# A change to a kernel

A Trainium2 kernel in Tile. Each change is traced through the code before it is run; then its result is given, and at the end why.

## The inputs

From the reference program:

~~~python
D_MODEL = 1024
BATCH = 1
SEQ = 1024
DEPTH = 1
N_MIXERS = 2
EPS = 1e-6
GLA_HEADS = 4
GLA_DK = D_MODEL // 2 // GLA_HEADS
GLA_DV = D_MODEL // GLA_HEADS
GLA_GATE_RANK = 16
GLA_GATE_TAU = 16.0
GLA_CHUNK = 64
GLA_IN = 2 * GLA_HEADS * GLA_DK + GLA_HEADS * GLA_DV + GLA_GATE_RANK + GLA_HEADS * GLA_DV
MLA_HEADS = 8
MLA_NOPE = 128
MLA_ROPE = 64
MLA_V = D_MODEL // MLA_HEADS
MLA_Q_LORA = D_MODEL // 4
MLA_KV_LORA = D_MODEL // 8
MLA_IN = MLA_Q_LORA + MLA_KV_LORA + MLA_ROPE
MLA_SCALE = (MLA_NOPE + MLA_ROPE) ** -0.5
ROPE_THETA = 10000.0
Q_BLOCK = 128
MOE_GROUPS = 8
MOE_PER_GROUP = 8
MOE_EXPERTS = MOE_GROUPS * MOE_PER_GROUP
MOE_TOPK = 2
MOE_FF = D_MODEL // 4
MOE_BLOCK = 128
CHUNK = 64
D_MIX = D_MODEL
SSD_WIDTH = D_MIX // 2
ATTN_WIDTH = D_MIX - SSD_WIDTH
SSD_HEAD_DIM = 64
SSD_HEADS = SSD_WIDTH // SSD_HEAD_DIM
SSD_GROUPS = 2
SSD_HPG = SSD_HEADS // SSD_GROUPS
SSD_STATE = 128
SSD_CONV = 4
SSD_CHUNK = CHUNK
ATTN_HEAD_DIM = 64
LEFT_CHUNKS = 8
def setup_inputs(seed=0):
    out = dict(first_inputs(seed))
    for name, value in second_inputs(seed + 1).items():
        if name != "x":
            out[name + "_2"] = value
    return out
def setup_inputs(seed=0):
    import zlib
    import numpy as np
    out = dict(_drawn_inputs(seed))
    spreads = {}
    factors = {'norm_mix_w_2': 2.916,
     'ssd_conv_b_2': 8.0,
     'd_skip_2': 23.2,
     'ssd_norm_w_2': 3.731,
     'rel_bias_2': 3.55,
     'norm_ffn_w_2': 2.987}
    for name, (base, spread) in spreads.items():
        noise = np.random.default_rng([zlib.crc32(name.encode()), seed]).standard_normal(out[name].shape)
        drawn = base * np.exp(spread * noise) if base else spread * noise
        out[name] = __import__('jax').numpy.asarray(drawn.astype(out[name].dtype))
    for name, factor in factors.items():
        out[name] = (out[name] * factor).astype(out[name].dtype)
    return out
~~~

## The kernel

This version passes the check below. Parts that the changes do not touch are left out, as marked.

~~~python
import itertools
from contextlib import ExitStack
import concourse.bass as bass
import concourse.tile as tile
from concourse import mybir
from concourse._compat import with_exitstack
F32 = mybir.dt.float32
F32R = mybir.dt.float32r
BF16 = mybir.dt.bfloat16
I32 = mybir.dt.int32
U32 = mybir.dt.uint32
ACT = mybir.ActivationFunctionType
ALU = mybir.AluOpType
AX = mybir.AxisListType
PSUM = bass.MemoryType.PSUM
DRAM = bass.MemoryType.DRAM
# ... lines 17 to 23 stand in the diff
    return bass.AP(tensor=ap.tensor, offset=ap.offset, ap=[[0, parts], [1, n]])
def interleave(main, *others):
    acc = [0.0] * len(others)
    live = [True] * len(others)
    for _ in main:
        for i, (g, rate) in enumerate(others):
            acc[i] += rate
            while live[i] and acc[i] >= 1.0:
                acc[i] -= 1.0
                try:
                    next(g)
                except StopIteration:
                    live[i] = False
    for i, (g, _) in enumerate(others):
        if live[i]:
            for _ in g:
                pass
def drain(g):
    for _ in g:
        pass
class Ring:
    def __init__(self, pool, bufs=1):
        self.pool, self.bufs, self.n = pool, bufs, {}
    def tile(self, shape, dt, name, tag=None, bufs=None):
        tag = tag or name
        b = bufs or self.bufs
        i = self.n.get(tag, 0)
        self.n[tag] = i + 1
        return self.pool.tile(shape, dt, name=name, tag=f"{tag}_{i % b}", bufs=1)
class Slots:
    N = 7
    def __init__(self, k):
        self.k = k
        self.of = list(range(self.N))
        for g in range(29):
            self.of += self.of[2 * g:2 * g + 2][::-1 if g in (1, 4, 7) else 1]
        self.early, self.rest = ExitStack(), ExitStack()
    def open_early(self):
        g = self.early.enter_context(self.k.tc.tile_pool(name="m_g", bufs=1, reuse_waits="tile"))
        self.xg = g.tile([128, D], F32, name="xg0")
        self.k.nc.gpsimd.memset(self.xg, 0.0)
        self.p0 = self.early.enter_context(self.k.tc.tile_pool(name="m_e", bufs=1, reuse_waits="tile"))
    def open_rest(self):
        self.ps = [self.rest.enter_context(self.k.tc.tile_pool(name=f"m_w{i}", bufs=1, side="right",
                                                               reuse_waits="tile")) for i in range(1, self.N)]
    def w13(self, i):
        return self.pool(i).tile([128, 8, 512], F32, name="w13", tag=f"w13_{i}", bufs=1)
    def w2(self, i):
        return self.pool(i).tile([128, 2, D], F32, name="w2", tag=f"w2_{i}", bufs=1)
    def pool(self, i):
        return self.ps[i - 1] if i else self.p0
class Kernel:
    def __init__(self, ctx, tc):
        self.tc, self.nc = tc, tc.nc
        self.const = ctx.enter_context(tc.tile_pool(name="const", bufs=1))
        self.dram = ctx.enter_context(tc.tile_pool(name="dram", bufs=1, space=DRAM))
        nc = self.nc
        c = self.const
        self.zero = c.tile([128, 128], F32, name="zero")
        nc.gpsimd.memset(self.zero, 0.0)
        self.ident = c.tile([128, 128], F32, name="ident")
        nc.gpsimd.affine_select(out=self.ident, in_=self.zero, pattern=[[-1, 128]],
                                compare_op=ALU.not_equal, fill=1.0, base=0, channel_multiplier=1)
        self.sm = Ring(ctx.enter_context(tc.tile_pool(name="sm", bufs=1)), 4)
        self.mhalf = c.tile([128, 1], F32, name="mhalf")
        nc.gpsimd.memset(self.mhalf, -0.5)
        self.one = c.tile([128, 1], F32, name="one")
        nc.gpsimd.memset(self.one, 1.0)
    def transpose(self, out, src):
        n = src.shape[0]
        self.nc.tensor.transpose(out, src, self.ident[0:n, 0:n])
    def hi_lo(self, hi, lo, src, lo_eng=None):
        nc = self.nc
        nc.scalar.copy(out=hi, in_=src)
        (lo_eng or nc.vector).tensor_tensor(out=lo, in0=src, in1=hi.bitcast(F32), op=ALU.subtract)
# ... lines 99 to 107 left out
def phase_gla(k, x, attn_norm, w_in, w_gate, b_gate, out_norm, w_o, ffn_norm, w_group, w_expert,
              cvec, w_ada, b_ada, x1_d, h2_d, mod_d, keep, slots, load_13, load_2):
    tc, nc = k.tc, k.nc
    V, S, G_ = nc.vector, nc.scalar, nc.gpsimd
# ... lines 112 to 114 left out
    with top:
# ... lines 116 to 190 left out
        def projV_tile(ws, vt, t):
            ps = pp.tile([128, 512], F32, name="pj", tag="pj")[:, 0:256]
            sl = slice(t * 128, t * 128 + 128)
            for kk in range(8):
                w = ws[kk // 4]
                cs = slice((kk % 4) * 256, (kk % 4) * 256 + 256)
# ... lines 197 to 201 left out
            S.copy(out=vt[:, t, :], in_=ps)
        v0 = hd.tile([128, NT, 256], F32, name="vt", tag="vt")
        wv0 = []
        def tile_in(t):
# ... lines 206 to 225 left out
            sl = slice(t * 128, (t + 1) * 128)
# ... lines 227 to 232 left out
            for _ in range(8):
# ... lines 234 to 237 left out
        def projT(w, evac):
            for half in range(2):
                ps = pp.tile([128, 512], F32, name="pj", tag="pj")
                sl = slice(half * 512, half * 512 + 512)
                for kk in range(8):
                    cs = slice(kk * 128, kk * 128 + 128)
# ... lines 244 to 250 left out
        def alr():
            w = hd.tile([128, 8, 2, 16], F32R, name="walr")
            k.hi_lo(w[:, :, 0, :], w[:, :, 1, :], walr_r)
            for half in range(2):
                ps = pp.tile([128, 512], F32, name="pj", tag="pj")[0:32, :]
                sl = slice(half * 512, half * 512 + 512)
# ... lines 257 to 260 left out
                S.copy(out=alrT[:, sl], in_=ps)
        heads = {}
        def along(h):
# ... lines 264 to 266 left out
            for half in range(2):
                sl = slice(half * 512, half * 512 + 512)
# ... lines 269 to 322 left out
        def core(h, s):
            st = heads[h]
            sl = slice(s * 128, s * 128 + 128)
            s0 = slice(s * 128, s * 128 + 64)
            s1 = slice(s * 128 + 64, s * 128 + 128)
# ... lines 328 to 336 left out
            S.copy(out=a[0:64, 64:128], in_=A[0:64, 128:192])
            if s < 7:
                ks = hd.tile([128, 128], F32, name="ks", tag="ks", bufs=2)
                S.copy(out=ks, in_=A[:, 192:320])
# ... lines 341 to 343 left out
            if s < 7:
                nc.tensor.matmul(dS, ks, vt[:, s, :], start=True, stop=True, skip_group_check=True)
            if s > 0:
                nc.tensor.matmul(o, st["e3"][:, sl], st["S"], start=True, stop=False, skip_group_check=True)
            nc.tensor.matmul(o, a, vt[:, s, :], start=(s == 0), stop=True, skip_group_check=True)
            yield
            if s < 7:
                Sn = hd.tile([128, 256], F32, name="S", tag="S", bufs=2)
# ... lines 352 to 354 left out
                    V.scalar_tensor_tensor(out=Sn, in0=st["S"], scalar=st["dec"][:, s:s + 1], in1=dS, op0=ALU.mult,
                                           op1=ALU.add)
# ... lines 357 to 370 left out
        def copy_to(dst):
            return lambda ps, sl: S.copy(out=dst[:, sl], in_=ps)
        def prep(h, wq):
# ... lines 374 to 384 left out
            for i, _ in enumerate(projT(wr0, copy_to(st["r"][:, 0, :]))):
# ... lines 386 to 389 left out
            for i, _ in enumerate(projT(wr1, copy_to(st["r"][:, 1, :]))):
# ... lines 391 to 438 left out
        for i, _ in enumerate(pipeline(tile_in, NT)):
# ... lines 440 to 447 left out
        for _ in prep(0, wq):
# ... lines 449 to 452 left out
        for h in range(1, 4):
# ... lines 454 to 465 left out
            for t in range(NT):
                for i, _ in enumerate(projV_tile(st["next"], st["v"], t)):
# ... lines 468 to 475 left out
        wo = [wq] + [whl.tile([128, 2, 1024], F32R, name="whl", tag="whl") for _ in range(2)]
# ... lines 477 to 485 left out
        def mm_o(t):
            ot = ohl.pop(t)
            for half in range(2):
                ps = pp.tile([128, 512], F32, name="pj", tag="pj")
                cs = slice(half * 512, half * 512 + 512)
# ... lines 491 to 497 left out
        for kk in range(1, 8):
# ... lines 499 to 505 left out
        for _ in range(8):
# ... lines 507 to 517 left out
        def tail(t):
            sl = slice(t * 128, t * 128 + 128)
# ... lines 520 to 538 left out
            S.copy(out=hT2[:, 0:4, :], in_=pss[0])
# ... lines 540 to 545 left out
            S.copy(out=route.L[:, t, :], in_=lg)
# ... lines 547 to 552 left out
        w0 = slots.w13(0), slots.w2(0)
        for t in range(NT):
            for i, _ in enumerate(first if t == 0 else mm_o(t)):
# ... lines 556 to 575 left out
        for _ in pend:
# ... lines 577 to 581 left out
class Router:
    def __init__(self, k, wop, bx, psum, keep):
        self.k, self.wop, self.bx, self.keep = k, wop, bx, keep
        nc = k.nc
        self.psum = psum
# ... lines 587 to 596 left out
        self.g8 = iota("g8", [8], [[GCAP, 8]])
# ... lines 598 to 600 left out
        nc.gpsimd.tensor_scalar(out=r, in0=r, scalar1=GCAP - 128.5, scalar2=65536.0, op0=ALU.is_gt, op1=ALU.mult)
# ... lines 602 to 612 left out
    def batch(self, t0, t1):
        k, nc, bx = self.k, self.k.nc, self.bx
        V = nc.vector
# ... lines 616 to 632 left out
        V.tensor_reduce(out=gm, in_=g, axis=AX.X, op=ALU.max)
        gd = new("gd", 8)
        V.tensor_tensor(out=gd, in0=g, in1=b8(gm), op=ALU.subtract)
# ... lines 636 to 642 left out
        V.tensor_tensor(out=el3, in0=self.L[:, t0:t1, 8:72].rearrange("p n (g j) -> p n g j", g=8),
                        in1=goh.unsqueeze(3).to_broadcast([128, n, 8, 8]), op=ALU.mult)
        el = new("el", 8)
        V.tensor_reduce(out=el, in_=el3.rearrange("p n g j -> p n j g"), axis=AX.X, op=ALU.add)
        em = new("em")
        V.tensor_reduce(out=em, in_=el, axis=AX.X, op=ALU.max)
        p = new("p", 8)
        V.tensor_tensor(out=p, in0=el, in1=b8(em), op=ALU.subtract)
# ... lines 651 to 653 left out
        V.tensor_reduce(out=gs, in_=gd, axis=AX.X, op=ALU.add)
        es = new("es")
        V.tensor_reduce(out=es, in_=p, axis=AX.X, op=ALU.add)
        V.reciprocal(out=es, in_=es)
        V.tensor_tensor(out=p, in0=p, in1=b8(es), op=ALU.mult)
        yield
        m = new("m12", 2)
        V.tensor_reduce(out=m[:, :, 0], in_=p, axis=AX.X, op=ALU.max)
        oh1 = first_max(p, m[:, :, 0], "a")
        yield
        V.scalar_tensor_tensor(out=p, in0=oh1, scalar=-4.0, in1=p, op0=ALU.mult, op1=ALU.add)
        V.tensor_reduce(out=m[:, :, 1], in_=p, axis=AX.X, op=ALU.max)
# ... lines 666 to 674 left out
        V.tensor_tensor(out=self.M[:, t0:t1, 0:64], in0=Ek[0], in1=Ek[1], op=ALU.add)
        yield
        ps = new("ps")
        V.tensor_tensor(out=ps, in0=m[:, :, 0], in1=m[:, :, 1], op=ALU.add)
        V.tensor_tensor(out=ps, in0=ps, in1=gs, op=ALU.mult)
        V.reciprocal(out=ps, in_=ps)
        V.tensor_tensor(out=F[:, :, 3:5], in0=m, in1=ps.unsqueeze(2).to_broadcast([128, n, 2]), op=ALU.mult)
# ... lines 682 to 698 left out
        V.tensor_tensor(out=g8, in0=rk[:, :, 64:72], in1=goh, op=ALU.mult)
        V.tensor_reduce(out=gr, in_=g8, axis=AX.X, op=ALU.add)
# ... lines 701 to 704 left out
        V.tensor_scalar(out=ov, in0=pos, scalar1=ECAP - 0.5, scalar2=4096.0, op0=ALU.is_gt, op1=ALU.mult)
        V.tensor_tensor(out=low, in0=low, in1=pos, op=ALU.add)
        V.tensor_tensor(out=F[:, :, 1:3], in0=low, in1=ov, op=ALU.add)
        gm = new("gm2")
        V.tensor_scalar(out=gm, in0=gr, scalar1=-128.0, scalar2=None, op0=ALU.add)
        rhs = new("rhs", 5, 8)
        V.tensor_tensor(out=rhs, in0=F.unsqueeze(3).to_broadcast([128, n, 5, 8]),
                        in1=goh.unsqueeze(2).to_broadcast([128, n, 5, 8]), op=ALU.mult)
        last = None
        for t in range(t0, t1 + 1):
# ... lines 715 to 721 left out
            for i, oh in enumerate(last or ()):
                nc.tensor.matmul(self.tbl[:, i * 40:i * 40 + 40], oh, rhs[:, t - 1 - t0].rearrange("p f g -> p (f g)"),
                                 start=(t == 1 and i == 0), stop=(t == NT and i == 1), skip_group_check=True)
# ... lines 725 to 729 left out
        V.tensor_tensor(out=goh, in0=goh, in1=self.g8.unsqueeze(1).to_broadcast([128, n, 8]), op=ALU.mult)
        V.tensor_reduce(out=gm, in_=goh, axis=AX.X, op=ALU.add)
        V.tensor_tensor(out=gm, in0=gm, in1=gr, op=ALU.add)
        far = new("far")
        V.tensor_scalar(out=far, in0=gr, scalar1=GCAP - 0.5, scalar2=4096.0, op0=ALU.is_gt, op1=ALU.mult)
        V.tensor_tensor(out=gm, in0=gm, in1=far, op=ALU.add)
        V.tensor_scalar(out=self.keep["slot"][:, t0:t1], in0=gm, scalar1=8.0 * GCAP, scalar2=None, op0=ALU.min)
    def finish(self):
        nc, bx, keep = self.k.nc, self.bx, self.keep
        V = nc.vector
# ... lines 740 to 743 left out
        V.tensor_scalar(out=keep["xr1"], in0=f, scalar1=2.0, scalar2=self.hoff, op0=ALU.mult, op1=ALU.add)
        for q in range(4):
            V.tensor_scalar(out=keep["cq"][:, q], in0=tab[:, :, 1:3, :], scalar1=-1.0 - 128.0 * q, scalar2=None,
                            op0=ALU.add)
        V.tensor_copy(keep["sg"], tab[:, :, 3:5, :])
    def count(self):
        nc, keep = self.k.nc, self.keep
        cnt = self.psum.tile([128, 72], F32, name="cnt", tag="rk")
        for t in range(NT):
            nc.tensor.matmul(cnt, self.ones, self.M[:, t, :], start=(t == 0), stop=(t == NT - 1))
        c = self.bx.tile([128, 72], F32, name="cntk", bufs=1)
        nc.scalar.copy(out=c, in_=cnt)
        nc.gpsimd.tensor_scalar(out=c[:, 0:64], in0=c[:, 0:64], scalar1=float(GCAP - ECAP), scalar2=None, op0=ALU.add)
        m = self.bx.tile([128, 1], F32, name="cntm")
        nc.vector.tensor_reduce(out=m, in_=c, axis=AX.X, op=ALU.max)
        nc.vector.tensor_copy(keep["most"], m)
def tok_rows(nc, pool, tok1, n, xrow, tag):
    e = pool.tile([128, n], F32, name="tble" + tag)
    nc.vector.tensor_scalar(out=e, in0=tok1, scalar1=0.5, scalar2=65536.0, op0=ALU.is_lt, op1=ALU.mult)
    nc.vector.scalar_tensor_tensor(out=e, in0=tok1, scalar=-1.0, in1=e, op0=ALU.add, op1=ALU.add)
    nc.vector.tensor_copy(xrow, e)
    return e
def make_keep(ctx, k):
    c = ctx.enter_context(k.tc.tile_pool(name="keep", bufs=1, side="right"))
    return dict(
        pos=c.tile([128, NT, 2], F32, name="pos"), gr=c.tile([128, NT], F32, name="gr"),
        F=c.tile([128, NT, 5], F32, name="F"), E=c.tile([128, NT, 2, 64], BF16, name="Eall"),
        sg=c.tile([128, 2, 2, 8], F32, name="sgate"), cq=c.tile([128, 4, 2, 2, 8], F32, name="cq"),
        most=c.tile([128, 1], I32, name="most"), xrow=c.tile([128, 8], I32, name="xrow"),
        xr1=c.tile([128, 8], I32, name="xr1"),
        slot=k.const.tile([128, NT], I32, name="slot"))
def expert_loads(k, w1, w3, w2):
    nc = k.nc
    def row(w, e):
        return w[e] if isinstance(e, int) else w[bass.ds(e, 1)].rearrange("o a b -> (o a) b")
    def load_13(e, w, parts=1):
        n = 8 // parts
        for k0 in range(0, 8, n):
            for c0, src in ((0, w1), (256, w3)):
                nc.sync.dma_start(out=w[:, k0:k0 + n, c0:c0 + 256],
                                  in_=row(src, e).rearrange("(p k) f -> p k f", k=8)[:, k0:k0 + n, :])
    def load_2(e, w):
        nc.sync.dma_start(out=w, in_=row(w2, e).rearrange("(p k) d -> p k d", k=2))
    return load_13, load_2
def phase_moe(k, h2_d, x1_d, y_d, keep, slots, load_13, load_2, w0):
    tc, nc = k.tc, k.nc
    V, S, G = nc.vector, nc.scalar, nc.gpsimd
    with ExitStack() as ctx:
        E = ctx.enter_context
        def pool(name, n, **kw):
            return Ring(E(tc.tile_pool(name=name, bufs=1, reuse_waits="tile", **kw)), n)
        slots.open_rest()
        sp = pool("m_s", 1)
        php = pool("m_ph", 1, space=PSUM)
        pyp = pool("m_py", 3, space=PSUM)
        ptp = pool("m_pt", 2, space=PSUM)
        phd = pool("m_phd", 1, space=PSUM)
        w13, w2 = {0: w0[0]}, {0: w0[1]}
        def get_13(*es):
            for e in es:
                w13[e] = slots.w13(slots.of[e])
                load_13(e, w13[e], 2 if e == 63 else 1)
        def get_2(*es):
            for e in es:
                w2[e] = slots.w2(slots.of[e])
                load_2(e, w2[e])
        get_13(1)
        get_2(1)
        i128 = sp.tile([128, 128], F32, name="mi128")
        G.iota(i128, pattern=[[1, 128]], base=0, channel_multiplier=0, allow_small_or_imprecise_dtypes=True)
        def at(rows):
            return bass.IndirectOffsetOnAxis(ap=rows.bitcast(U32), axis=0)
        def gather(dst, src, rows, n=T):
            G.indirect_dma_start(out=dst, out_offset=None, in_=src, in_offset=at(rows), bounds_check=n - 1,
                                 oob_is_err=False)
# ... lines 819 to 830 stand in the diff
            hid = sp.tile([128, 2, 128], F32, name="hid")
            V.tensor_tensor(out=hid[0:n].rearrange("s k p -> s p k"), in0=sg[0:n].rearrange("s (p k) -> s p k", k=2),
                            in1=h[0:n, 256:512].rearrange("s (p k) -> s p k", k=2), op=ALU.mult)
            return hid[0:n]
        def down_t(hid):
            n = hid.shape[0]
            ps = phd.tile([128, 2, 128], F32, name="mhd", tag="mhd")
            for j in range(2):
                k.transpose(ps[:, j, 0:n], hid[:, j, :])
            hT = sp.tile([128, 2, 128], F32, name="hidT")
            V.tensor_copy(hT[:, :, 0:n], ps[:, :, 0:n])
            return hT
        def down(hT, *ws):
            n = 64 * len(ws)
            y = sp.tile([128, D], F32, name="my")
            for half, copy in ((0, S.copy), (1, V.tensor_copy)):
                cs = slice(half * 512, half * 512 + 512)
                ps = pyp.tile([128, 512], F32, name="mpy", tag="mpy")
                for kk in range(2):
                    for c, w in enumerate(ws):
                        nc.tensor.matmul(ps[c * 64:c * 64 + 64, :], hT[:, kk, c * 64:c * 64 + 64], w[:, kk, cs],
                                         start=(kk == 0), stop=(kk == 1), skip_group_check=True)
                copy(y[0:n, cs], ps[0:n])
                yield y[0:n]
        NP = 32
        for e in (2, 4):
            get_13(e, e + 1)
            get_2(e, e + 1)
# ... lines 859 to 865 stand in the diff
            G.affine_select(out=tri, in_=ones, pattern=[[1, 128]], compare_op=ALU.is_gt, fill=0.0, base=0,
                            channel_multiplier=-1)
            ok = ov.tile([128, NT, 2], F32, name="ook")
            V.tensor_scalar(out=ok, in0=keep["pos"], scalar1=ECAP - 0.5, scalar2=None, op0=ALU.is_gt)
            far = ov.tile([128, NT], F32, name="ofar")
            V.tensor_scalar(out=far, in0=keep["gr"], scalar1=GCAP - 0.5, scalar2=None, op0=ALU.is_gt)
            V.tensor_tensor(out=ok, in0=ok, in1=far.unsqueeze(2).to_broadcast([128, NT, 2]), op=ALU.max)
            M = ov.tile([128, NT, 64], BF16, name="oM")
            j64 = sp.tile([128, 4, 64], F32, name="oj64", tag="hid")
            for t in range(NT):
                for c in range(2):
                    V.tensor_scalar(out=j64[:, c, :], in0=keep["E"][:, t, c, :], scalar1=ok[:, t, c:c + 1], scalar2=None,
                                    op0=ALU.mult)
                V.tensor_tensor(out=M[:, t, :], in0=j64[:, 0, :], in1=j64[:, 1, :], op=ALU.add)
            ps = pyp.tile([128, 512], F32, name="ocnt", tag="mpy")
            for t in range(NT):
                nc.tensor.matmul(ps[:, 0:64], ones, M[:, t, :], start=(t == 0), stop=(t == NT - 1))
            blk = ov.tile([128, 64], F32, name="oblk")
            bi = ov.tile([128, 64], I32, name="obi")
            V.tensor_scalar(out=bi, in0=ps[:, 0:64], scalar1=63.0, scalar2=None, op0=ALU.add)
            V.tensor_single_scalar(out=bi, in_=bi, scalar=6, op=ALU.logical_shift_right)
            V.tensor_copy(blk, bi)
            one = ov.tile([128, 64], F32, name="oone")
            V.memset(one, 1.0)
            cum = ov.tile([128, 64], F32, name="ocum")
            V.tensor_tensor_scan(out=cum, data0=one, data1=blk, initial=0.0, op0=ALU.mult, op1=ALU.add)
            base = one
            V.tensor_tensor(out=base, in0=cum, in1=blk, op=ALU.subtract)
            V.tensor_scalar(out=base, in0=base, scalar1=64.0, scalar2=None, op0=ALU.mult)
            i32 = ov.tile([128, NB], F32, name="oi32")
            G.iota(i32, pattern=[[1, NB]], base=0, channel_multiplier=0, allow_small_or_imprecise_dtypes=True)
            eb = ov.tile([128, NB], F32, name="oeb")
            for j in range(0, NB, 4):
                V.tensor_tensor(out=j64, in0=cum.unsqueeze(1).to_broadcast([128, 4, 64]),
                                in1=i32[:, j:j + 4].unsqueeze(2).to_broadcast([128, 4, 64]), op=ALU.is_le)
                V.tensor_reduce(out=eb[:, j:j + 4], in_=j64, axis=AX.X, op=ALU.add)
            ebi = ov.tile([128, NB], I32, name="oebi")
            V.tensor_scalar(out=ebi, in0=eb, scalar1=63.0, scalar2=None, op0=ALU.min)
            sl = ov.tile([128, NT, 2], F32, name="osl")
            for t in range(NT):
                ps = pyp.tile([128, 512], F32, name="ork", tag="mpy")
                for s_ in range(t):
                    nc.tensor.matmul(ps[:, 0:64], ones, M[:, s_, :], start=(s_ == 0), stop=False)
                nc.tensor.matmul(ps[:, 0:64], tri, M[:, t, :], start=(t == 0), stop=True)
                V.tensor_tensor(out=j64[:, 2, :], in0=ps[:, 0:64], in1=base, op=ALU.add)
                for c in range(2):
                    V.tensor_tensor(out=j64[:, c, :], in0=keep["E"][:, t, c, :], in1=j64[:, 2, :], op=ALU.mult)
                    V.tensor_reduce(out=sl[:, t, c:c + 1], in_=j64[:, c, :], axis=AX.X, op=ALU.add)
            V.tensor_tensor(out=sl, in0=sl, in1=ok, op=ALU.mult)
            si = ov.tile([128, 2, NT, 2], I32, name="osi")
            V.tensor_copy(si[:, 0], sl)
            V.tensor_single_scalar(out=si[:, 1], in_=si[:, 0], scalar=6, op=ALU.logical_shift_right)
            V.tensor_single_scalar(out=si[:, 0], in_=si[:, 0], scalar=63, op=ALU.bitwise_and)
            lo = ov.tile([128, NT, 2], F32, name="olo")
            hi = ov.tile([128, NT, 2], F32, name="ohi")
            V.tensor_copy(lo, si[:, 0])
            V.tensor_copy(hi, si[:, 1])
            tbl = php.tile([128, 512], F32, name="otbl", tag="mh")[:, 0:2 * NB]
            for c in range(2):
                for t in range(NT):
                    oh = sp.tile([128, 256], F32, name="ooh", tag="sg")[:, 0:128]
                    V.tensor_scalar(out=oh, in0=i128, scalar1=lo[:, t, c:c + 1], scalar2=None, op0=ALU.is_equal)
                    rhs = ov.tile([128, 2 * NB], F32, name="orhs")
                    V.tensor_scalar(out=rhs[:, 0:NB], in0=i32, scalar1=hi[:, t, c:c + 1], scalar2=ok[:, t, c:c + 1],
                                    op0=ALU.is_equal, op1=ALU.mult)
                    V.tensor_scalar(out=rhs[:, NB:2 * NB], in0=rhs[:, 0:NB], scalar1=keep["F"][:, t, 3 + c:4 + c],
                                    scalar2=None, op0=ALU.mult)
                    V.tensor_scalar(out=rhs[:, 0:NB], in0=rhs[:, 0:NB], scalar1=keep["F"][:, t, 0:1], scalar2=None,
                                    op0=ALU.mult)
                    nc.tensor.matmul(tbl, oh, rhs, start=(c == 0 and t == 0), stop=(c == 1 and t == NT - 1))
            og = ov.tile([128, 2 * NB], F32, name="ogate")
            V.tensor_copy(og, tbl)
            ox = ov.tile([128, NB], I32, name="oxrow")
            tok_rows(nc, ov, og[:, 0:NB], NB, ox, "o")
            wa, wb = slots.w13(6), slots.w2(6)
            x = ov.tile([64, D], F32, name="ox")
            V.memset(x, 0.0)
            for j in range(NB):
                e = nc.sync.value_load(ebi[0:1, j:j + 1], min_val=0, max_val=63)
# ... lines 945 to 958 stand in the diff
                scatter(x1_d, xa, ox[0:64, j:j + 1])
        yp = pool("m_y", 1)
        x0 = [slots.xg, yp.tile([128, D], F32, name="xg1")]
        x1 = [yp.tile([128, 512], F32, name=f"xh{i}") for i in range(2)]
        Y0, Y1 = yp.tile([128, D], F32, name="Y0"), yp.tile([128, 512], F32, name="Y1")
        N1 = GCAP - 128
        def gather_group(g):
            b = g % 2
            gather(x0[b], h2_d, keep["xrow"][:, g:g + 1])
            gather(x1[b][0:64 + N1], h2_d.rearrange("t (h c) -> (t h) c", h=2), keep["xr1"][0:64 + N1, g:g + 1], 2 * T)
        def write_group(g):
            r = g * GCAP
            S.dma_start(out=y_d[r:r + 128, :], in_=Y0)
            for half in range(2):
                S.dma_start(out=y_d[r + 128:r + GCAP, half * 512:half * 512 + 512], in_=Y1[half * 64:half * 64 + N1])
        def masks(p):
            g, q = divmod(p, 4)
            s = sp.tile([128, 2, 128], F32, name="Ms", bufs=2)
            w = sp.tile([128, 2, 128], F32, name="Mw")
            for i in range(2):
                c1, c2 = (keep["cq"][:, q, i, c, g:g + 1] for c in range(2))
                g1, g2 = (keep["sg"][:, i, c, g:g + 1] for c in range(2))
                a = sp.tile([128, 128], F32, name="Ma")
                V.tensor_scalar(out=a, in0=i128, scalar1=c1, scalar2=None, op0=ALU.is_equal)
                V.scalar_tensor_tensor(out=s[:, i, :], in0=i128, scalar=c2, in1=a, op0=ALU.is_equal, op1=ALU.add)
                V.tensor_scalar(out=w[:, i, :], in0=i128, scalar1=c2, scalar2=g2, op0=ALU.is_equal, op1=ALU.mult)
                V.scalar_tensor_tensor(out=w[:, i, :], in0=a, scalar=g1, in1=w[:, i, :], op0=ALU.mult, op1=ALU.add)
# ... lines 986 to 1003 stand in the diff
            k.transpose(ps[:, 0:128], w[:, 0, :])
            k.transpose(ps[:, 128:192], w[0:64, 1, :])
            wT = sp.tile([128, 192], F32, name="MwT", bufs=2)
            S.copy(out=wT, in_=ps)
            return wT
        def rows_out(p, wT, y):
            first = p % 4 == 0
            def into(out, ps, copy):
                if first:
                    copy(out, ps)
                else:
                    V.tensor_tensor(out=out, in0=ps, in1=out, op=ALU.add)
            for half in range(2):
                cs = slice(half * 512, half * 512 + 512)
                ps = pyp.tile([128, 512], F32, name="mpy", tag="mpy")
                nc.tensor.matmul(ps, wT[:, 0:128], y[:, cs], start=True, stop=True)
                into(Y0[:, cs], ps, (S.copy, V.tensor_copy)[half])
            ps = pyp.tile([128, 512], F32, name="mpy", tag="mpy")
            for half in range(2):
                nc.tensor.matmul(ps[half * 64:half * 64 + 64], wT[:, 128:192], y[:, half * 512:half * 512 + 512],
                                 start=True, stop=True, skip_group_check=True)
# ... lines 1025 to 1030 stand in the diff
        gather_group(0)
        gather_group(1)
        S.activation(out=k.sm.tile([128, 1], F32, name="ready", bufs=1), in_=k.one, func=ACT.Silu)
        get_13(6)
        get_2(6)
        def pair(d, q):
            return d.pop(2 * q), d.pop(2 * q + 1)
        m = masks(0)
        wT, ys, hid = {}, {}, None
        for p in range(NP):
# ... lines 1041 to 1049 stand in the diff
                m = masks(p + 1)
            if p % 4 == 3 and p // 4 + 2 < 8:
                gather_group(p // 4 + 2)
            if p:
                d = down(hT, *pair(w2, p - 1))
                ys[p - 1] = next(d)
                if p == NP - 1:
                    hT = down_t(hid)
                drain(d)
                get_2(*(e for e in (2 * p + 5, 2 * p + 6) if e < 64))
        rows_out(NP - 2, wT.pop(NP - 2), ys.pop(NP - 2))
        y = list(down(hT, *pair(w2, NP - 1)))[-1]
        rows_out(NP - 1, wT.pop(NP - 1), y)
def pipeline(make, n, every=1, front=False):
    live, started, tick = [], 0, 0
    while started < n or live:
        new = started < n and tick % every == 0
        if new:
            live.append(make(started))
            started += 1
        for g in live[-1:] + live[:-1] if front and new else list(live):
            try:
                next(g)
            except StopIteration:
                live.remove(g)
        tick += 1
        yield
def phase_two(k, p, x1_d, y_d, slot, mod_d, xr_d, out):
    tc, nc = k.tc, k.nc
    V, S, G = nc.vector, nc.scalar, nc.gpsimd
    top = ExitStack()
    def pool(stack, name, n, side="left", **kw):
        return Ring(stack.enter_context(tc.tile_pool(name=name, bufs=1, side=side, reuse_waits="tile", **kw)), n)
    with top:
        sm = pool(top, "c_sm", 4)
        ck = pool(top, "c_k", 1, "right")
        raw = pool(top, "c_raw", 3, "right")
        mix = top.enter_context(ExitStack())
        x0s, h1s, sds = ExitStack(), ExitStack(), ExitStack()
        h_d = k.dram.tile([128, 8, T], F32, name="h_d")
        act_d = k.dram.tile([22 * 128, T], F32, name="act_d")
        with ExitStack() as mixer:
            yp = pool(top, "c_y", 1, "right")
            whp = pool(top, "c_whl", 1, "right")
            WH = whp.tile([128, 4, 2, 1024], F32R, name="whl2", tag="whl2")
            wn = itertools.count(2)
            rh = ExitStack()
            hp = pool(rh, "c_h", 1, "right")
            hT = hp.tile([128, 2, 8, T], F32R, name="hT2")
            halves = (slice(0, 512), slice(512, 1024))
            split_eng = [None]
            def wraw(src_ap, kn, r=None):
                r = raw.tile([128, 1024], F32, name="wraw2", tag="wraw2") if r is None else r
                nc.sync.dma_start(out=r.rearrange("p (k c) -> p k c", k=kn), in_=src_ap)
                return r
            def wtile(src_ap, kn):
                return wsplit2(wraw(src_ap, kn))
            def wsplit2(r):
                w = WH[:, next(wn) % 4]
                k.hi_lo(w[:, 0, :], w[:, 1, :], r, split_eng[0])
                return w
            w_in = p["w_in"]
            def wcols(c0, tile=wtile):
                return tile(w_in[:, c0:c0 + 128].rearrange("(k p) c -> p k c", p=128), 8)
            def wrows(c0, k0):
                return wtile(w_in[k0 * 128:(k0 + 4) * 128, c0:c0 + 256].rearrange("(k p) c -> p k c", p=128), 4)
            def wrows512(c0, k0, tile=wtile):
                return tile(w_in[k0 * 128:(k0 + 2) * 128, c0:c0 + 512].rearrange("(k p) c -> p k c", p=128), 2)
            def projT(pd, w, evac):
                for half in range(2):
                    ps = pd.tile([128, 512], F32, name="pj2", tag="pj2")
                    sl = slice(half * 512, half * 512 + 512)
                    for kk in range(8):
                        cs = slice(kk * 128, kk * 128 + 128)
# ... lines 1124 to 1131 left out
            with ExitStack() as att:
# ... lines 1133 to 1136 left out
                with ExitStack() as nrm:
# ... lines 1138 to 1146 left out
                    def row(t):
                        if t < NT:
                            G.indirect_dma_start(out=xs[t], out_offset=None, in_=y_d,
                                                 in_offset=bass.IndirectOffsetOnAxis(ap=slot[:, t:t + 1].bitcast(U32),
                                                                                     axis=0),
                                                 bounds_check=8 * GCAP, oob_is_err=False, compute_op=ALU.add)
                    def spread(i):
                        for half, copy in ((0, S.copy), (1, V.tensor_copy)):
                            cs = slice(half * 512, half * 512 + 512)
                            ps = ptr.tile([128, 512], F32, name="prow", tag="ptrn")
                            nc.tensor.matmul(ps, ones[0:1, :], rows[0:1, i, cs], start=True, stop=True)
                            copy(rows[:, i, cs], ps)
# ... lines 1159 to 1178 left out
                    def tile_norm(t):
# ... lines 1180 to 1200 left out
                        for cs in halves if t == 0 else (slice(0, D),):
# ... lines 1202 to 1208 left out
                        sl = slice(t * 128, t * 128 + 128)
                        for half in range(2):
# ... lines 1211 to 1214 left out
                            ks = slice(half * 4, half * 4 + 4)
# ... lines 1216 to 1220 left out
                        for kk in range(8):
                            w = wv[kk // 2]
                            cs = slice((kk % 2) * 512, (kk % 2) * 512 + 512)
# ... lines 1224 to 1229 left out
                        S.copy(out=v[:, t, :], in_=ps)
# ... lines 1231 to 1233 left out
                    for _ in range(2):
# ... lines 1235 to 1259 left out
                rev = bass.AP(tensor=R.tensor, offset=R.offset + 256, ap=[list(R.ap[0]), [-1, 256]])
# ... lines 1261 to 1270 left out
                def qk_proj(hp_, w0, box):
                    q = b1.tile([128, T], F32, name="q2", tag="q2")
                    kt = b1.tile([128, T], F32, name="k2", tag="k2")
                    def evq(ps, sl):
                        src = bass.AP(tensor=ps.tensor, offset=ps.offset + 127,
                                      ap=[list(ps.ap[0]), [128, 4], [-1, 128]])
# ... lines 1277 to 1283 left out
                    yield from projT(pd, wk, lambda ps, sl: S.copy(out=kt[:, sl], in_=ps))
                    box["qk"] = (q, kt, pair_bias(hp_))
                def attend(hp_, q, kt, bias):
                    def unit(i):
                        nk = min(i + 1, 5)
                        return nk, nk * 128, (i + 1 - nk) * 128, slice(i * 128, i * 128 + 128)
# ... lines 1290 to 1314 left out
                    def soft2(i, st):
                        n = unit(i)[1]
                        for sc, sume, _ in st:
                            V.reciprocal(out=sume, in_=sume)
                        for sc, sume, _ in st:
                            V.tensor_scalar(out=sc[:, 0:n], in0=sc[:, 0:n], scalar1=sume, scalar2=None, op0=ALU.mult)
                    def value(i, st, between):
# ... lines 1322 to 1324 left out
                        for g0 in range(0, m, 4):
# ... lines 1326 to 1330 left out
                            (V.tensor_copy if g0 == 4 else S.copy)(out=PT[:, g0:g0 + gn, :], in_=pt[:, 0:gn, :])
# ... lines 1332 to 1339 left out
                        for j in range(nk):
                            for e in range(2):
                                c0 = hp_ * 128 + e * 64
                                nc.tensor.matmul(po[64 * e:64 * e + 64, :], v[:, k0 // 128 + j, c0:c0 + 64],
                                                 PT[:, e * nk + j, :], start=(j == 0), stop=(j == nk - 1),
                                                 skip_group_check=True)
# ... lines 1346 to 1348 left out
                        src = bass.AP(tensor=po.tensor, offset=po.offset + 127, ap=[list(po.ap[0]), [-1, 128]])
# ... lines 1350 to 1368 left out
                def z_proj():
                    for c0 in (0, 256):
                        ws = box["wz"]
                        for t in range(NT):
# ... lines 1373 to 1375 left out
                            sl = slice(t * 128, t * 128 + 128)
                            for kk in range(8):
                                w = ws[kk // 4]
                                cs = slice((kk % 4) * 256, (kk % 4) * 256 + 256)
# ... lines 1380 to 1384 left out
                            S.copy(out=z[:, t, c0:c0 + 256], in_=ps)
# ... lines 1386 to 1415 left out
            xT = (pool(x0s, "c_x0", 1).tile([128, 8, 512], F32, name="xbcT0"), x1t)
# ... lines 1417 to 1436 left out
            with ExitStack() as cv:
# ... lines 1438 to 1456 left out
                for half in range(2):
                    ps = pd.tile([128, 512], F32, name="pj3", tag="pj2")[0:16, :]
                    sl = slice(half * 512, half * 512 + 512)
# ... lines 1460 to 1463 left out
                    S.copy(out=dT[:, sl], in_=ps)
                def conv_tile(c):
                    u = cp.tile([128, T + 3], F32, name="u4", tag="u4")
                    G.memset(u[:, 0:3], 0.0)
                    o = [xT[i][:, c, :] for i in range(2)]
                    def evac(ps, sl):
                        S.activation(out=o[sl.start // 512], in_=ps, func=ACT.Identity, scale=cw[:, 3, c:c + 1],
                                     bias=cb[:, c:c + 1])
                        S.copy(out=u[:, 3 + sl.start:3 + sl.stop], in_=ps)
# ... lines 1473 to 1512 left out
                for c in range(8):
# ... lines 1514 to 1526 left out
                    for i, _ in enumerate(projT(pd, w, ev)):
# ... lines 1528 to 1568 left out
            with sds as sd:
# ... lines 1570 to 1591 left out
                def tile_ssd(t):
                    nonlocal st
                    sl = slice(t * 128, t * 128 + 128)
                    hs4 = slice(t % 4 * 128, t % 4 * 128 + 128)
                    xh = xT[t // 4]
# ... lines 1597 to 1607 left out
                    S.copy(out=xs, in_=px.rearrange("p a b -> p (a b)"))
# ... lines 1609 to 1613 left out
                    S.copy(out=Bt, in_=pb[:, 0:2, :])
# ... lines 1615 to 1633 left out
                    py = p1.tile([128, 512], F32, name="py", tag="py")
                    for h in range(8):
                        hs = slice(h * 64, h * 64 + 64)
                        if h % 2 == 0:
                            nc.tensor.matmul(py[:, h * 64:h * 64 + 128], xh[:, h // 2, hs4], dskip[:, h // 2, :],
                                             start=True, stop=False, skip_group_check=True)
                        nc.tensor.matmul(py[:, hs], L[:, h, :], X[:, hs], start=False, stop=True, skip_group_check=True)
# ... lines 1641 to 1691 left out
                    for half in range(2):
# ... lines 1693 to 1696 left out
                        for j in range(4):
                            kk = half * 4 + j
                            hs = slice(kk * 128, kk * 128 + 128)
# ... lines 1700 to 1721 left out
                def up_half(n, half, ps):
                    c, b = order[n], n % 2
                    for kk in range(8):
                        cs = slice(kk * 128, kk * 128 + 128)
# ... lines 1726 to 1731 left out
                    S.copy(out=U[b][:, 2 + half * 512:514 + half * 512], in_=ps)
# ... lines 1733 to 1739 left out
                for i, _ in enumerate(pl):
# ... lines 1741 to 1774 left out
                    if i > 18:
                        for _ in range(2):
                            next(fill, None)
                drain(fill)
        with ExitStack() as ff:
# ... lines 1780 to 1871 left out
            def product(n):
# ... lines 1873 to 1877 left out
                for kk in range(4):
                    cs = slice(kk * 128, kk * 128 + 128)
                    nc.tensor.matmul(ps, w[:, 0, cs], hi[:, kk, :], start=(kk == 0 and q in (1, 6, 7, 5)), stop=False,
                                     skip_group_check=True)
                    nc.tensor.matmul(ps, w[:, 0, cs], lo[:, kk, :], start=False, stop=False, skip_group_check=True)
                    nc.tensor.matmul(ps, w[:, 1, cs], hi[:, kk, :], start=False, stop=(kk == 3), skip_group_check=True)
# ... lines 1884 to 1887 left out
            def post(n):
                j, q = n // 7 + 2, ORDER[n % 7]
                if q == 1:
                    S.copy(out=X1, in_=psum[j, "A"])
# ... lines 1892 to 1897 left out
                elif q == 2:
                    acts[j] = act_tile(j)
                    scale(acts[j][:, 0:512], psum[j, "A"], j)
                    S.copy(out=Ug[:, 2:514], in_=psum[j, "A"])
# ... lines 1902 to 1972 left out
            def take(q, n0, into, kk):
                for i in range(n0):
# ... lines 1975 to 2032 left out
            def dmm(i, t):
                q, kk = steps[i]
                a, w = parts[i]
                ps, ts = tiles4[q][t], slice(t * 128, t * 128 + 128)
                nc.tensor.matmul(ps, a[:, 0, ts], w[:, 0, :], start=(kk == 0 and q != 3), stop=False,
                                 skip_group_check=True)
                nc.tensor.matmul(ps, a[:, 0, ts], w[:, 1, :], start=False, stop=False, skip_group_check=True)
                nc.tensor.matmul(ps, a[:, 1, ts], w[:, 0, :], start=False, stop=(kk == 10), skip_group_check=True)
            def evac(q, u):
                if q == 2:
                    S.copy(out=XA[u], in_=tiles4[1][u])
                elif q == 7:
                    add(O11[u], tiles4[2][u], XA[u])
                elif q == 6:
                    S.copy(out=XB[u], in_=tiles4[7][u])
# ... lines 2048 to 2066 left out
            def normed(t, pair, ss, first=False):
# ... lines 2068 to 2071 left out
                for c in (1, 0):
                    if first and c == 0:
                        S.mul(out=pair[c], in_=pair[c], mul=s1)
                    else:
                        V.scalar_tensor_tensor(out=pair[c], in0=pair[c], scalar=s1, in1=fin[c], op0=ALU.mult,
                                               op1=ALU.mult)
                    nc.sync.dma_start(out=out[t * 128:(t + 1) * 128, halves[c]], in_=pair[c])
# ... lines 2079 to 2108 left out
            for n in range(NP):
                j, pos = n // 7 + 2, n % 7
                for _ in range(2):
# ... lines 2112 to 2114 left out
                if n == NP - 5:
# ... lines 2116 to 2118 left out
                    stage += [x[:, m, :] for x in [raw.tile([128, 2, 512], F32, name="wraw2", tag="wraw2")
                                                   for _ in range(3)] for m in range(2)]
# ... lines 2121 to 2155 left out
            for i, (q, kk) in enumerate(steps[:N - 4]):
# ... lines 2157 to 2194 left out
                if kk == 0 and q != 3:
                    tiles4[q] = [pu() for _ in range(4)]
# ... lines 2197 to 2233 left out
def two_blocks(ctx, tc: tile.TileContext, a, out):
# ... lines 2235 to 2242 left out
    y_d = d.tile([8 * GCAP + 1, D], F32, name="y_d")
    k.nc.sync.dma_start(out=y_d[8 * GCAP:8 * GCAP + 1, :].rearrange("o (a b) -> (o a) b", b=128), in_=k.zero[0:8, :])
# ... lines 2245 to 2255 left out
def kernel(**inputs):
# ... lines 2257 to 2263 left out
    for name in _INS + list(_TWO.values()):
# ... lines 2265 to 2275 left out
~~~

## The check

Each version is built for the chip and then run in the instruction-level simulator with its race detector on. The run must end, and the outputs must be finite and agree with the reference within bounds. A version can fail by a data race, a semaphore race, a deadlock, NaN or inf, wrong values, a read of memory that it has not written, or a refusal by the build. The simulator fills memory that was never written with NaN and refuses most reads of bytes that still belong to an earlier tile. Tile gives a tile its slot at its first write; tiles of one tag take their slots in the order in which the code first writes them, while other ready work may be reordered; a deadlock over slots is found when the kernel is built.

## Change 1, to the kernel above

~~~diff
--- before.py
+++ after.py
@@ -17,7 +17,7 @@
 EPS = 1e-6
 T = 1024
 GCAP = 168
-ECAP = 64
+ECAP = 56
 D = 1024
 NT = 8
 def bcast_rows(ap, n, parts=128):
@@ -819,12 +819,11 @@
         def scatter(dst, src, rows, n=T):
             G.indirect_dma_start(out=dst, out_offset=at(rows), in_=src, in_offset=None, bounds_check=n - 1,
                                  oob_is_err=False)
-        def hidden(xT, *ws):
+        def hidden(h, xT, n0, *ws):
             n = 64 * len(ws)
-            h = php.tile([128, 512], F32, name="mh", tag="mh")
             for kk in range(8):
                 for c, w in enumerate(ws):
-                    nc.tensor.matmul(h[c * 64:c * 64 + 64, :], xT[:, kk, c * 64:c * 64 + 64], w[:, kk, :],
+                    nc.tensor.matmul(h[c * 64:c * 64 + n0, :], xT[:, kk, c * n0:c * n0 + n0], w[:, kk, :],
                                      start=(kk == 0), stop=(kk == 7), skip_group_check=True)
             sg = sp.tile([128, 256], F32, name="sg")
             S.activation(out=sg[0:n], in_=h[0:n, 0:256], func=ACT.Silu)
@@ -859,7 +858,7 @@
         most = nc.values_load(keep["most"][0:1, 0:1], min_val=0, max_val=4 * T)
         with tc.If(most > GCAP), ExitStack() as over:
             ov = Ring(over.enter_context(tc.tile_pool(name="m_ov", bufs=1)), 1)
-            NB = -(-(2 * T // 64 + 6 * (T // (GCAP + 1))) // 4) * 4 if (ECAP, GCAP) == (64, 168) else 96
+            NB = -(-int(2 * T / min(ECAP + 1, 64) + (8 - ECAP / 32) * (T // (GCAP + 1))) // 4) * 4
             ones = ov.tile([128, 128], BF16, name="oones")
             V.memset(ones, 1.0)
             tri = ov.tile([128, 128], BF16, name="otri")
@@ -945,14 +944,14 @@
                 load_13(e, wa)
                 load_2(e, wb)
                 gather(x, h2_d, ox[0:64, j:j + 1])
-                xT = sp.tile([128, 8, 128], F32, name="xT")
+                xT = sp.tile([128, 8, 64], F32, name="oxT", tag="xT")
                 for half in range(2):
                     ps = ptp.tile([128, 4, 128], F32, name="mtr", tag="mtr")
                     for i in range(4):
                         kk = half * 4 + i
                         k.transpose(ps[:, i, 0:64], x[:, kk * 128:(kk + 1) * 128])
-                    S.copy(out=xT[:, half * 4:half * 4 + 4, 0:64], in_=ps[:, :, 0:64])
-                y = list(down(down_t(hidden(xT, wa)), wb))[-1]
+                    S.copy(out=xT[:, half * 4:half * 4 + 4, :], in_=ps[:, :, 0:64])
+                y = list(down(down_t(hidden(php.tile([128, 512], F32, name="omh", tag="mh"), xT, 64, wa)), wb))[-1]
                 xa = sp.tile([128, 8, 128], F32, name="oxa", tag="xT")[0:64].rearrange("p a b -> p (a b)")
                 gather(xa, x1_d, ox[0:64, j:j + 1])
                 V.scalar_tensor_tensor(out=xa, in0=y, scalar=og[0:64, NB + j:NB + j + 1], in1=xa, op0=ALU.mult, op1=ALU.add)
@@ -986,18 +985,18 @@
             return s, w
         def slots_in(p, s):
             a, b = x0[p // 4 % 2], x1[p // 4 % 2]
-            ps = [ptp.tile([128, 4, 128], F32, name="mtr", tag="mtr") for _ in range(2)]
-            xT = sp.tile([128, 8, 128], F32, name="xT")
-            for j in range(4):
-                cs = slice(j * 128, j * 128 + 128)
-                for half in range(2):
-                    nc.tensor.matmul(ps[half][:, j, :], a[:, half * 512 + j * 128:half * 512 + j * 128 + 128], s[:, 0, :],
-                                     start=True, stop=False, skip_group_check=True)
-                for half, r in ((0, slice(0, 64)), (1, slice(64, 128))):
-                    nc.tensor.matmul(ps[half][:, j, :], b[r, cs], s[r, 1, :], start=False, stop=True,
+            ps = [ptp.tile([128, 4, 2, ECAP], F32, name="mtr", tag="mtr") for _ in range(2)]
+            xT = sp.tile([128, 8, 2 * ECAP], F32, name="xT")
+            s = s.rearrange("p i (c n) -> p i c n", c=2)[:, :, :, 0:ECAP]
+            for kk in range(8):
+                nc.tensor.matmul(ps[kk // 4][:, kk % 4], a[:, kk * 128:kk * 128 + 128], s[:, 0], start=(kk % 4 == 0),
+                                 stop=False, skip_group_check=True)
+            for half, r in ((0, slice(0, 64)), (1, slice(64, 128))):
+                for j in range(4):
+                    nc.tensor.matmul(ps[half][:, j], b[r, j * 128:j * 128 + 128], s[r, 1], start=False, stop=(j == 3),
                                      skip_group_check=True)
-            for half in range(2):
-                S.copy(out=xT[:, half * 4:half * 4 + 4, :], in_=ps[half])
+                S.copy(out=xT[:, half * 4:half * 4 + 4, :].rearrange("p k s -> p (k s)"),
+                       in_=ps[half].rearrange("p k c n -> p (k c n)"))
             return xT
         def turned(w):
             ps = phd.tile([128, 192], F32, name="mwt", tag="mwt")
@@ -1025,6 +1024,8 @@
             into(Y1, ps, S.copy)
             if p % 4 == 3:
                 write_group(p // 4)
+        h = php.tile([128, 512], F32, name="mh", tag="mh")
+        V.memset(h, 0.0)
         V.memset(x0[1], 0.0)
         for b in range(2):
             V.memset(x1[b], 0.0)
@@ -1041,9 +1042,9 @@
             if p:
                 hT = down_t(hid)
             xT = slots_in(p, m[0])
-            hid = hidden(xT, *pair(w13, p))
             if p > 1:
                 rows_out(p - 2, wT.pop(p - 2), ys.pop(p - 2))
+            hid = hidden(h, xT, ECAP, *pair(w13, p))
             wT[p] = turned(m[1])
             get_13(*(e for e in (2 * p + 7, 2 * p + 8) if e < 64))
             if p + 1 < NP:
~~~

### Trace

1. The hunks, in order.
 - `ECAP` goes from 64 to 56.
 - `hidden` takes `h` and `n0`. It writes `h[c*64 : c*64+n0]` from `xT[:, kk, c*n0 : c*n0+n0]`.
 - `NB` gets a formula in `ECAP` and `GCAP`.
 - The overflow loop uses `oxT` `[128, 8, 64]` under tag `xT`, with PSUM tile `omh` under tag `mh`.
 - `slots_in` uses PSUM tiles `[128, 4, 2, 56]` under tag `mtr` and `xT` `[128, 8, 112]`. It has a new matmul order and new start/stop flags.
 - One lasting `h` (tag `mh`) is allocated and cleared by VectorE.
 - `hidden` moves behind `rows_out(p - 2)`.

2. `ECAP`: do its other users stay consistent? `Router.batch` uses `scalar1=ECAP - 0.5`, so positions 56 and up get 4096 added and match no column of `i128`. `count` adds `GCAP - ECAP` = 112 to each expert count, so `most > GCAP` means some count is over 56. The overflow branch uses `keep["pos"]` against `ECAP - 0.5`, the same boundary at 55.5. Every dropped slot is therefore one the branch picks up. The line computing `low` is left out. The printed `-1.0 - 128.0 * q` fits a pitch of 64 columns per expert, which the new `(c n)` split with c=2 also assumes.

3. `NB`: 2·1024/57 = 35.93; (8 − 1.75)·(1024 // 169 = 6) = 37.5; the sum is 73.43 and int gives 73. `-73 // 4` = −19, so `NB` = 76. With 64 it gives 32 + 36 = 68, the old value. The loop `range(0, NB, 4)` ends at 72 with a full slice 72:76. `tbl` uses 152 of 512 columns. The `ov` tiles grow by about nine times 32 bytes, and the total cannot be formed from the printed lines. Is 76 enough blocks? At most 35 experts can reach 57 entries, and the second term allows for groups past 168. The count holds.

4. The overflow loop. `oxT` is filled by two copies `[128, 4, 64]` from `ps[:, :, 0:64]`, so all 512 elements per partition are written before use. `hidden(..., 64, wa)` reads `xT[:, kk, 0:64]` and writes `h[0:64]`, then reads `h[0:64]`; nothing unwritten is read. `oxa` keeps `[128, 8, 128]` under tag `xT`, so that slot keeps 4096 bytes. `oxT`'s last reader is `hidden`, before `oxa` is first written by the gather. The order of first writes matches the code order, so one slot is enough.

5. `slots_in` shapes. `s` is `[128, 2, 128]`, split to `[128, 2, 2, 64]` and cut to `[128, 2, 2, 56]`. `s[:, 0]` is `[128, 2, 56]`, 112 moving columns with a gap of 8. `ps[kk // 4][:, kk % 4]` is `[128, 2, 56]`, contiguous. The tile holds 448 fp32, 1792 bytes, within a 2 KiB bank. Every later dimension is an element step inside the partition, so the operands are legal. The copy flattens 448 contiguous elements on both sides.

6. `slots_in` flags. Does one start per bank lose sums? In bank `ps[0]`, kk=0 starts: it clears the bits of the whole bank on all four quadrants, then writes columns 0:112. kk=1 without start finds clear bits at 112:224 and overwrites; kk=2 and kk=3 do the same up to 448. kk=4 starts in `ps[1]`, another bank. Then half 0 adds rows 0:64 of `b` to columns j·112, where bits are now set, and half 1 adds rows 64:128 into `ps[1]`. The Trainium skill's PSUM page names this idiom: the first flag only on the first matmul issued in that bank, with disjoint columns for later groups. Matmuls start and complete in program order. kk=0 through kk=3 share the same inputs, so nothing printed makes a later one ready sooner. No sum is lost.

7. Row tiles: could two different row tiles write one bank together? `ps[0]` takes the full 128 rows, then row tile 0:64; `ps[1]` takes the full rows, then 64:128. The half-height tiles go to different banks, and a full-height matmul shares rows with each of them. The ScalarE copy of `ps[0]` can run while TensorE writes `ps[1]`; those are separate banks, and each copy depends on its own tile's writers. No conflict appears.

8. `hidden` with n0=56. For c=0 the output is partitions 0–55 from `xT` columns 0:56; for c=1 it is 64–119 from 56:112. Starts at 0 and 64 are legal column tiles. `S.activation` reads `h[0:128, 0:256]`, so who wrote partitions 56–63 and 120–127? `V.memset(h, 0.0)` does, once, ahead of the loop; VectorE may write fp32 in PSUM. Does a start matmul later spoil those rows? The PSUM page says only bits are cleared and inactive partitions of a written quadrant keep their data. The bits set there never matter, because kk=0 always starts and no matmul names those rows. They stay 0 through p=0, p=15 and p=31; SiLU gives 0 and the product is 0, so `hid` is finite on all 128 rows.

9. Downstream of the zero rows. `down_t` transposes all 128 rows and `down` still uses pitch 64, giving zero `y` rows at 56–63 and 120–127. `turned(w)` has zero weights there, since positions of 56 and up were pushed out by 4096. Zero times zero adds nothing and no NaN enters.

10. Lasting `h`: slot and hazards. `mh` has one slot; its earlier holders `otbl` and `omh` lie inside the If and are finished there. `h` is first written by the memset after that block, and no later tile asks for `mh`, so no deadlock over the slot can form. Trip p+1's first matmul must follow trip p's SiLU and multiply, reads of the same tile. Tile tracks those accesses and puts in the semaphores, as it did when the slot was released each trip. PSUM holds 1 + 3 + 2 + 2 = 8 banks, as before.

11. The move of `rows_out`. Within a trip, `pyp` is first written by `rows_out(p-2)` (three tiles) and then `down(p-1)` (two), the same order as before, since `hidden` uses no `pyp`. `wT.pop(p-2)` and `ys.pop(p-2)` were set in trips p−2 and p−1. For p=2 these are `wT[0]` and `ys[0]`, present. `hid` of p−1 is read by `down_t(hid)` ahead of the new `hid`; at p=31, `hT = down_t(hid)` still follows `hidden`. No cycle forms.

12. Forecast. The riskiest new access is the read of `h` rows 56–63 and 120–127, closed by `V.memset(h, 0.0)` and by starts that leave inactive data alone. The single start per bank in `slots_in` closes through disjoint columns in order. What remains open is the hidden line for `low` and the unseen space total. A pass is expected.

Verdict before the run: it passes the check (chance of passing: 85 in 100).

### Result

The version passed the check.

## Why change 1 passed

A near version read memory that it had not written, or went out of bounds:

~~~text
RuntimeError: Attempt to read data for psum tensor mh_9979 (id: 714) accessed memory that's potentially conflicting with
  - pj_4268 (line 52, id: 234)
~~~

From that version to this one:

~~~diff
--- before.py
+++ after.py
@@ -820,7 +820,6 @@
             G.indirect_dma_start(out=dst, out_offset=at(rows), in_=src, in_offset=None, bounds_check=n - 1,
                                  oob_is_err=False)
-        def hidden(xT, n0, *ws):
+        def hidden(h, xT, n0, *ws):
             n = 64 * len(ws)
-            h = php.tile([128, 512], F32, name="mh", tag="mh")
             for kk in range(8):
                 for c, w in enumerate(ws):
@@ -953,5 +952,5 @@
                         k.transpose(ps[:, i, 0:64], x[:, kk * 128:(kk + 1) * 128])
                     S.copy(out=xT[:, half * 4:half * 4 + 4, :], in_=ps[:, :, 0:64])
-                y = list(down(down_t(hidden(xT, 64, wa)), wb))[-1]
+                y = list(down(down_t(hidden(php.tile([128, 512], F32, name="omh", tag="mh"), xT, 64, wa)), wb))[-1]
                 xa = sp.tile([128, 8, 128], F32, name="oxa", tag="xT")[0:64].rearrange("p a b -> p (a b)")
                 gather(xa, x1_d, ox[0:64, j:j + 1])
@@ -1026,4 +1025,6 @@
             if p % 4 == 3:
                 write_group(p // 4)
+        h = php.tile([128, 512], F32, name="mh", tag="mh")
+        V.memset(h, 0.0)
         V.memset(x0[1], 0.0)
         for b in range(2):
@@ -1044,5 +1045,5 @@
             if p > 1:
                 rows_out(p - 2, wT.pop(p - 2), ys.pop(p - 2))
-            hid = hidden(xT, ECAP, *pair(w13, p))
+            hid = hidden(h, xT, ECAP, *pair(w13, p))
             wT[p] = turned(m[1])
             get_13(*(e for e in (2 * p + 7, 2 * p + 8) if e < 64))
~~~

The weakest place is the SiLU read of `h[0:n, 0:256]` with n = 128. With `n0` = 56 the matmuls write only partitions 0–55 and 64–119, so 56–63 and 120–127 get nothing from them; the multiply reads those rows of columns 256:512 too.

`V.memset(h, 0.0)` writes all 128 rows of one tile that every trip then reuses. The PSUM page says a first-flag matmul clears bits and leaves the data of inactive partitions alone, so those 16 rows stay zero through all 32 trips. SiLU of zero is zero, so `hid` is finite there.

The near version took `h = php.tile(...)` inside `hidden` on each call, with no memset. The tile gets its bytes, but 16 rows are never written under its name. Its message says that a read of `mh_9979` met bytes that still count as `pj_4268`'s, the name of an earlier phase's projection tile. The message does not name the instruction; the SiLU is likely the first such read. The deciding rule, that the simulator refuses most reads of bytes that still belong to an earlier tile, this one among them, comes from the check and the message.

In the kernel before the change, each matmul wrote 64 rows per expert, so two experts filled all 128. Whether the stale rows would harm a chip result was not run.

The trace in hindsight. The forecast was right. Step 8 decided it: it names partitions 56–63 and 120–127 and closes them with the memset. One step is false. Step 2 says "`most > GCAP` means some count is over 56", speaking of expert counts. `count` takes the maximum over 72 columns and adds 112 only to the first 64; columns 64:72, which `rk[:, :, 64:72]` with `goh` marks as group counts, open the branch above 168. Step 3's remark that the second term "allows for groups past 168" is a reading of a formula, not a derivation. The pass settles the open space total of step 12. It shows no wrong effect of the left-out `low` line on these inputs; whether the overflow branch ran is not shown.

To carry over. When matmuls are narrowed to fewer output partitions while the evacuation still reads the full range, check who writes the skipped rows under that tile's name. A single clear protects later trips only if they reuse the same tile.
